# A change to a kernel

A Trainium2 kernel in raw Bass. Each change is traced through the code before it is run; then its result is given, and at the end why.

## The inputs

From the reference program:

~~~python
D_MODEL = 2048
BATCH = 1
SEQ = 256
DEPTH = 1
DEC_BATCH = 8
DEC_SEQ = 8
PAST_LEN = 2048
PAGE_SIZE = 128
N_META = 16
MIX_WIDTH = D_MODEL
GLA_WIDTH = MIX_WIDTH // 2
GLA_HEADS = 4
GLA_DV = GLA_WIDTH // GLA_HEADS
GLA_DK = GLA_DV // 2
GLA_KEY_WIDTH = GLA_HEADS * GLA_DK
GLA_RANK = 16
GLA_GATE_NORM = 16.0
GLA_CHUNK = 64
S5_WIDTH = MIX_WIDTH - GLA_WIDTH
S5_GROUP = 16
S5_GROUPS = S5_WIDTH // S5_GROUP
S5_STATE = 64
N_GROUPS = 4
EXPERTS_PER_GROUP = 8
N_EXPERTS = N_GROUPS * EXPERTS_PER_GROUP
EXPERT_HIDDEN = D_MODEL // 4
TOP_K = 2
EXPERT_BLOCK = 128
EPS = 1e-6
IN_COLS = 2 * GLA_KEY_WIDTH + 2 * GLA_WIDTH + GLA_RANK + S5_WIDTH
kernel_name = 'hymba_gla_s5_hmoe_step'
~~~

The reference program's inputs, by name, type and shape:

~~~text
x_prompt: float32 [1, 256, 2048]
x_sample: float32 [8, 8, 2048]
state_gla: float32 [1, 8, 4, 128, 256]
state_s5_re: float32 [1, 8, 64, 64]
state_s5_im: float32 [1, 8, 64, 64]
meta: float32 [16, 2048]
g_mix: float32 [1, 2048]
w_in: float32 [1, 2048, 4112]
w_gk2: float32 [1, 16, 512]
b_gk: float32 [1, 512]
g_gla: float32 [1, 4, 256]
lam_re: float32 [1, 64, 64]
lam_im: float32 [1, 64, 64]
log_dt: float32 [1, 64]
s5_b_re: float32 [1, 64, 64, 16]
s5_b_im: float32 [1, 64, 64, 16]
s5_c_re: float32 [1, 64, 16, 64]
s5_c_im: float32 [1, 64, 16, 64]
d_skip: float32 [1, 64, 16]
w_glu: float32 [1, 1024, 1024]
b_glu: float32 [1, 1024]
w_out: float32 [1, 2048, 2048]
g_ffn: float32 [1, 2048]
w_rg: float32 [1, 2048, 4]
b_rg: float32 [1, 4]
w_re: float32 [1, 4, 2048, 8]
b_re: float32 [1, 4, 8]
w_gate: float32 [1, 32, 2048, 512]
w_up: float32 [1, 32, 2048, 512]
w_down: float32 [1, 32, 512, 2048]
g_final: float32 [2048]
~~~

## The kernel

This version passes the check below. Parts that the changes do not touch are left out, as marked.

~~~python
import math
from contextlib import ExitStack
import concourse.bass as bass
from concourse import mybir
F32 = mybir.dt.float32
I32 = mybir.dt.int32
U32 = mybir.dt.uint32
BF16 = mybir.dt.bfloat16
ALU = mybir.AluOpType
ACT = mybir.ActivationFunctionType
AX = mybir.AxisListType
D = 2048
KT = D // 128
# ... lines 14 to 32 left out
SPC = CL // DSEQ
NG, EPG, NE, HID = 4, 8, 32, 512
CAP = 32
EPR = 4
SLOTS = EPR * CAP
NA = 2 * TO
NOVF = (NA - 1) // (CAP + 1)
NROUND = NE // EPR
GPAD = 8
NL = GPAD + NE
NOP = (NOVF + EPR - 1) // EPR
EPS = 1e-6
# ... lines 45 to 50 left out
NO_ROW = 4096
# ... lines 52 to 94 left out
def build(nc, A):
    ctx = ExitStack()
    with ctx:
# ... lines 98 to 100 left out
        ps = ctx.enter_context(nc.psum_tensor("ps", [128, 8, 512], F32))
# ... lines 102 to 130 left out
        xr = arena[0:XT_ROWS, at_v:at_v + 3 * D].rearrange("p (t d) -> p t d", t=3)
# ... lines 132 to 146 left out
        Psel = r.take(3, SLOTS)
        slot = r.take(SLOTS)
# ... lines 149 to 151 left out
        fold, slotL = r.take(128), r.take(128)
        Psel2 = Region(arena, r.at, 384).take(3, SLOTS)
        hsel, gfinX = r.take(512), r.take(512)
        xrow0 = Region(arena, at_c + D, D).take(D)
        yq = Region(arena, at_c + D, 512).take(512)
        xcol, wrow, wq, rowf, rowc = r.take(1), r.take(1), r.take(1), r.take(1), r.take(1)
        row_p, row_s = r.take(1).bitcast(I32), r.take(1).bitcast(I32)
        ssq, slotq, slot3 = r.take(4), r.take(1), r.take(1)
        fold2, x4h = r.take(2, CAP), r.take(EPR)
        r = Region(arena, at_b + D, SIZE_B - D)
        xT = r.take(KT, SLOTS)
        GUs = r.take(HID)
        Hs = r.take(4, CAP)
        HT = r.take(4, CAP)
        xrow = r.take(D)
        diag = Region(arena, r.at - D, D).take(3, 4, 128)
# ... lines 168 to 170 left out
        Os = r.take(D)
        slotB, ewtB = r.take(2, TO), r.take(2, TO)
        Wh, Wsel = r.take(2, TO), r.take(TO)
        row_scale, tok = r.take(128), r.take(3, 2)
# ... lines 175 to 213 left out
        hrow = Region(arena, at_d, 6144).take(3, D)
        hn = Region(arena, at_d + 6144, 6144).take(3, D)
# ... lines 216 to 237 left out
        gfin = Region(arena, at_x2, 2688).take(D)
        xT2 = Region(arena, at_x2, 2688).take(KT, SLOTS)
        next_first = [arena[:, at_x2:at_x2 + 2048], xrow]
        Wsel3 = Region(arena, at_x2 + D, 640).take(TO)
        Os3 = xrow[:, 0:512]
        hlT = Region(arena, at_x2, 2688).take(6, 128)
        r = Region(arena, at_x2 + D, 640)
# ... lines 245 to 252 left out
        ovexp = r.take(EPR * NOP).bitcast(I32)
        novf = r.take(1).bitcast(I32)
        ssum = r.take(16)
# ... lines 256 to 258 left out
        sloti = r.take(SLOTS).bitcast(I32)
        r = Region(arena, at_b + D + 2 * TO, KT * SLOTS - 2 * TO)
# ... lines 261 to 271 left out
        logT = Region(arena, at_b + D, 2 * TO).take(2, TO, parts=NL)
        r = Region(arena, at_b + D + KT * SLOTS, HID + 4 * CAP + 4 * CAP)
        ovcmp = r.take(EPR * NOP, NE)
        ovf = r.take(EPR * NOP)
# ... lines 276 to 360 left out
        weights_used = sem("weights_used")
# ... lines 362 to 368 left out
        gu_copied = sem("gu_copied")
        gu_turned = sem("gu_turned")
        silu_ready = sem("silu_ready")
        hid_ready = sem("hid_ready")
# ... lines 373 to 378 left out
        last_added = sem("last_added")
# ... lines 380 to 382 left out
        fin_ss = [sem(f"fin_ss{t}") for t in range(3)]
        fin_rstd = [sem(f"fin_rstd{t}") for t in range(3)]
# ... lines 385 to 388 left out
        wq_ready = sem("wq_ready")
        rowf_ready = sem("rowf_ready")
# ... lines 391 to 401 left out
        TR = [128, 128, 64]
# ... lines 403 to 414 left out
        hn_rows = nc.dram_tensor("hn_rows", (TO, D), F32, kind="Internal").ap()
        def gate_up(i):
            return ps[:, 1, 256 * (i % 2):256 * (i % 2) + 256].rearrange("p (k x t) -> p k x t", k=4, x=2)
# ... lines 418 to 421 left out
        def _(sp):
# ... lines 423 to 491 left out
            def expert_weights(e, first, pieces, fine=False):
                step = 1 if fine else 2
                for j in pieces[::step]:
# ... lines 495 to 501 left out
                    if first is not None:
                        sp.wait_ge(weights_used, 12 * first + (used - 12))
# ... lines 504 to 558 left out
            with sp.Fori(3, NE - EPR) as e:
                expert_weights(e, e, range(12))
            with sp.If(n_over > 0):
                with sp.Fori(0, NOP) as o:
                    for i in range(EPR):
                        e = sp.value_load(ovexp[0:1, bass.ds(EPR * o + i, 1)], min_val=0, max_val=NE - 1)
                        expert_weights(e, EPR * o + (NE - EPR + i), range(12))
                sp.nop()
            for i in range(EPR):
                order = [0, 2, 1, 3, 4, 6, 5, 7, 8, 9, 10, 11] if i == EPR - 1 else range(12)
                expert_weights(NE - EPR + i, EPR * n_over + (NE - EPR + i), order, i == EPR - 1)
            outs = [A["y_prompt"][0, 0:128, :], A["y_prompt"][0, 128:256, :], A["y_sample"].rearrange("b t d -> (b t) d")]
            for t in range(3):
                sp.wait_ge(fin_ready, t + 1)
                sp.dma_start(outs[t], hn[0:TR[t], t, :]).then_inc(y_stored, 16)
            sp.wait_ge(y_scattered, 32)
        @block.gpsimd
        def _(pool):
# ... lines 577 to 774 left out
            st(gp.memset(ssum, 1.0))
            st(gp.iota(sloti, pattern=[[1, SLOTS]], base=0, channel_multiplier=0))
            st(gp.iota(slotpi, pattern=[[0, 1]], base=0, channel_multiplier=1))
            st(gp.iota(toki, pattern=[[-128, 3]], base=NO_ROW, channel_multiplier=-1))
# ... lines 779 to 787 left out
            st(gp.tensor_copy(tok[:, :, 0], toki))
            st.sync()
            pool.sem_inc(rconst, 1)
            for x in range(2):
                st(gp.tensor_tensor(fold2[:, x], ident[:, 2 * CAP * x:2 * CAP * x + CAP],
                                    ident[:, 2 * CAP * x + CAP:2 * CAP * x + 2 * CAP], ALU.add))
            st(gp.tensor_copy(slotL.rearrange("p (x s) -> p x s", x=4), bc(sloti[:, SLOTS - CAP:SLOTS].unsqueeze(1), 1, 4)))
            st(gp.tensor_scalar(slotq, slotp, float(SLOTS * (NROUND - 1)), None, ALU.add))
            st(gp.tensor_tensor(x4h, hmask, iota32[:, 0:EPR], ALU.mult))
            st.sync()
            st(gp.tensor_scalar(slotL, slotL, float(SLOTS * (NROUND - 1)), None, ALU.add))
            st(gp.tensor_tensor(fold.rearrange("p (x s) -> p x s", x=4), bc(fold2[:, 0:1], 1, 4), bc(fold2[:, 1:2], 1, 4),
# ... lines 800 to 804 left out
            st(gp.tensor_scalar(slot3, xcol, -float(CAP), float(2 * CAP), ALU.mult, ALU.add))
# ... lines 806 to 812 left out
            for x in range(4):
                pool.dma_start(gfinX[CAP * x:CAP * x + CAP], A["g_final"][512 * x:512 * x + 512]
                               .rearrange("(a d) -> a d", a=1).broadcast_to([CAP, 512])).then_inc(gains_loaded, 16)
# ... lines 816 to 841 left out
        def _(act):
# ... lines 843 to 849 left out
            def load_table(func):
                st.sync()
                st(sc.activation(warm, ident[0:1, 0:1], func))
            load_table(ACT.Exp)
# ... lines 854 to 858 left out
            load_table(ACT.Sqrt)
            def square(t):
# ... lines 861 to 863 left out
                ejunk = arena[0:XT_ROWS, D * (t % 2):D * (t % 2) + D]
                sc.activation(ejunk, xr[:, t, :], ACT.Square, accum_out=xss[0:XT_ROWS, t:t + 1]).then_inc(xn_sq, 1)
            def root(t):
                act.wait_ge(xn_rstd, 2 * t + 1)
                sc.activation(xss[0:XT_ROWS, t:t + 1], xss[0:XT_ROWS, t:t + 1], ACT.Sqrt).then_inc(xn_sqrt, 1)
# ... lines 869 to 871 left out
            load_table(ACT.Exp)
# ... lines 873 to 994 left out
            for p in range(len(TILES)):
# ... lines 996 to 1018 left out
                if TILES[p] == ("glu", 5):
                    act.wait_ge(o_sqrt, 1)
                    sc.activation(gss[:, 0:NCH - 1], gss[:, 0:NCH - 1], ACT.Sqrt).then_inc(o_sqrt, 1)
# ... lines 1022 to 1035 left out
            load_table(ACT.Sqrt)
            act.wait_ge(stores, 6 * 16)
            for i in range(8):
                for t in range(3):
# ... lines 1040 to 1042 left out
                    sc.activation(hjunk[0:TR[t]], hrow[0:TR[t], t, 256 * i:256 * i + 256], ACT.Square,
                                  accum_out=ssp[0:TR[t], t, i:i + 1]).then_inc(h_ss, 1)
# ... lines 1045 to 1050 left out
            sc.activation(hss[:, 0:3], hss[:, 0:3], ACT.Sqrt).then_inc(h_rstd, 1)
            def scale_h(t):
                sc.activation(hn[0:TR[t], t, :], hrow[0:TR[t], t, :], ACT.Copy, scale=tok[0:TR[t], t, 1:2])\
                  .then_inc(hn_ready, 1)
            load_table(ACT.Exp)
            for i in range(2):
                act.wait_ge(ex_in, i + 1)
                x_ = (x4.rearrange("p t g -> p (t g)"), x1.rearrange("p t g -> p (t g)"))[i]
                sc.activation(x_, x_, ACT.Exp).then_inc(ex_out, 1)
            def expert(m, i, inputs, last=False, ending=False):
                n = EPR * m + i
                if isinstance(n, int) and n == 0:
                    act.wait_ge(small_done, 1)
                act.wait_ge(gu_turned, n + 1)
                sc.activation(Hs, gate_up(i)[:, :, 0, :], ACT.Silu).then_inc(silu_ready, 1)
                if last:
                    return
                first = isinstance(m, int) and m == 0
                if first and i == 0:
                    return
                act.wait_ge(weights_used, 12 * (n + 1))
                if ending:
                    sc.activation(Os3[0:64], ps[0:64, 6, :], ACT.Copy).then_inc(out_a, 2)
                    return
                if not first:
                    act.wait_ge(sc_done, 6 * m)
                for i_ in (0, 1) if first and i == 1 else (i,):
                    for x in range(2):
                        sc.activation(Os[CAP * i_:CAP * i_ + CAP, 512 * x:512 * x + 512],
                                      ps[CAP * x:CAP * x + CAP, 6 + i_ % 2, :], ACT.Copy).then_inc(out_a, 1)
# ... lines 1081 to 1084 left out
            load_table(ACT.Silu)
            expert(0, 0, 0)
            expert(0, 1, None)
            act.wait_ge(h_rstd, 3)
            for t in range(3):
                scale_h(t)
            expert(0, 2, None)
            expert(0, 3, 1)
            n_over = act.value_load(novf[0:1, 0:1], min_val=0, max_val=NOP)
            with act.Fori(1, NROUND - 1) as m:
                expert(m, 0, None)
                expert(m, 1, None)
                expert(m, 2, None)
                expert(m, 3, m + 1)
            with act.If(n_over > 0):
                with act.Fori(0, NOP) as o:
                    expert(o + (NROUND - 1), 0, o + (NROUND - 1))
                    for i in range(1, EPR):
                        expert(o + (NROUND - 1), i, None)
                act.nop()
            def token_root(t):
                act.wait_ge(last_added, 2 * (t + 1))
                sc.activation(hn[0:TR[t], t, :], hrow[0:TR[t], t, :], ACT.Square, accum_out=ssum[0:TR[t], 8 + t:9 + t])\
                  .then_inc(fin_rstd[t], 1)
                act.wait_ge(fin_ss[t], 1)
                sc.activation(ssum[0:TR[t], 8 + t:9 + t], ssum[0:TR[t], 8 + t:9 + t], ACT.Sqrt).then_inc(fin_rstd[t], 1)
            m_last = n_over + (NROUND - 1)
            expert(m_last, 0, m_last)
            copy_gains((0, 1, 2, 3))
            expert(m_last, 1, None)
            expert(m_last, 2, None, False, True)
            load_table(ACT.Sqrt)
# ... lines 1117 to 1126 stand in the diff
            act.wait_ge(yq_root, 1)
            sc.activation(ssq[:, 1:2], ssq[:, 1:2], ACT.Sqrt).then_inc(yq_root, 1)
        @block.vector
        def _(dve):
            ve = nc.vector
            st = Steps(dve, dve_steps)
            def mean(t):
                v = xss[0:XT_ROWS, t:t + 1]
                dve.wait_ge(xn_sq, t + 1)
                ve.tensor_scalar(v, v, 1.0 / D, EPS, ALU.mult, ALU.add).then_inc(xn_rstd, 1)
            def inverse(t):
                dve.wait_ge(xn_sqrt, t + 1)
                ve.reciprocal(rstd_x[0:XT_ROWS, t, :], bc(xss[0:XT_ROWS, t:t + 1], 1, 128)).then_inc(xn_rstd, 1)
            def part(n):
                t, g = n // 4, n % 4
                dve.wait_ge(xn_turned, n + 1)
                ve.tensor_tensor(xnT[:, 4 * g:4 * g + 4, XT_ROWS * t:XT_ROWS * t + XT_ROWS],
                                 ps[:, XB[n % 4], 0:4 * XT_ROWS].rearrange("p (k t) -> p k t", k=4),
                                 bc(gmix[:, 4 * g:4 * g + 4].unsqueeze(2), 2, XT_ROWS), ALU.mult).then_inc(xn_ready, 1)
            def normalise(g):
                if g < 3:
                    dve.wait_ge(raw_read, g + 1)
                else:
                    dve.wait_ge(proj_done, 1)
                x = xnT[:, 4 * g:4 * g + 4, :]
                ve.tensor_tensor(x, x, bc(rstd_row.unsqueeze(1), 1, 4), ALU.mult).then_inc(xn_ready, 1)
            dve.wait_ge(ldt_loaded, 16)
            ve.tensor_copy(ldt_x, bc(ldt_ld.unsqueeze(2), 2, P)).then_inc(ldt_spread, 1)
            dve.wait_ge(arg_ready, 1)
# ... lines 1156 to 1412 left out
            ve.tensor_scalar(g10, g10, 1.0 / DV, EPS, ALU.mult, ALU.add).then_inc(o_sqrt, 1)
# ... lines 1414 to 1442 left out
            for t in range(3):
                st(ve.tensor_reduce(hss[0:TR[t], t:t + 1], ssp[0:TR[t], t, :], AX.X, ALU.add))
            st.sync()
            ve.tensor_scalar(hss[:, 0:3], hss[:, 0:3], 1.0 / D, EPS, ALU.mult, ALU.add).then_inc(h_rstd, 1)
# ... lines 1447 to 1449 left out
            ve.reciprocal(tok[:, :, 1], hss[:, 0:3]).then_inc(h_rstd, 1)
# ... lines 1451 to 1457 left out
            for t in range(3):
                rr = slice(0, TR[t])
                st(ve.scalar_tensor_tensor(out=Lg[rr, t, :], in0=ps[rr, 4, NL * t:NL * t + NL], scalar=tok[rr, t, 1:2],
# ... lines 1461 to 1495 left out
            st(ve.tensor_scalar(u2[2], u2[0], CAP - 0.5, None, ALU.is_ge))
            st(ve.scalar_tensor_tensor(out=u2[3], in0=eid, scalar=float(CAP), in1=u2[0], op0=ALU.mult, op1=ALU.add))
            st.sync()
            st(ve.scalar_tensor_tensor(out=u2[4], in0=u2[2], scalar=float(NO_ROW), in1=u2[3], op0=ALU.mult, op1=ALU.add))
# ... lines 1500 to 1502 left out
            for t in range(3):
                dve.wait_ge(p_half, t + 1)
                ve.scalar_tensor_tensor(out=Psel[:, t], in0=slot, scalar=u2[4][:, t, 1:2], in1=Psel2[:, t],
# ... lines 1506 to 1508 left out
            st(ve.tensor_scalar(t32[0], cnt, 1.0, 1.0 / CAP, ALU.max, ALU.mult))
            st.sync()
            st(ve.tensor_scalar(t32[1], t32[0], -(CAP + 1) / (2.0 * CAP), MAGIC, ALU.add, ALU.add))
# ... lines 1512 to 1523 left out
            ve.tensor_scalar(rowid, ps[:, 1, 0:1], -1.0, float(NO_ROW), ALU.mult, ALU.add).then_inc(row_known, 1)
# ... lines 1525 to 1536 left out
            st(ve.tensor_scalar(u2[1], u2[1], float(NE - 1), float(CAP), ALU.add, ALU.mult))
# ... lines 1538 to 1544 left out
            st(ve.tensor_tensor(ovcmp[0:1], bc(ovc[0:1, :].unsqueeze(1), 1, EPR * NOP),
                                bc(iota32[0:1, 0:EPR * NOP].unsqueeze(2), 2, NE), ALU.is_le))
# ... lines 1547 to 1556 left out
            def to_diagonals():
                for t in range(3):
                    for k in range(4):
                        src = (destf, ewt)[k // 2][0:TR[t], t, k % 2:k % 2 + 1]
                        ve.tensor_scalar(diag[0:TR[t], t, k, 0:TR[t]], ident[0:TR[t], 0:TR[t]], src, None, ALU.mult)\
# ... lines 1562 to 1566 left out
            def way_back(m, column=slotp):
# ... lines 1568 to 1572 left out
                else:
                    dve.wait_ge(whalf, m)
                    ve.tensor_scalar(slotp, slotp, float(SLOTS), None, ALU.add).then_inc(wstep, 1)
                    dve.wait_ge(wstep, m)
                    dve.wait_ge(wsel_ready, m)
                    dve.wait_ge(sc_done, 6 * m)
                ve.scalar_tensor_tensor(out=Wh, in0=slotB, scalar=column, in1=ewtB, op0=ALU.is_equal, op1=ALU.mult)\
                    .then_inc(whalf, 1)
                dve.wait_ge(whalf, m + 1)
                ve.tensor_tensor(Wsel, Wh[:, 0], Wh[:, 1], ALU.add).then_inc(wsel_ready, 1)
            def add_part(m, i, last=False):
                t, j = i // 2, i % 2
                b_ = 4 - 2 * j
                dve.wait_ge(sc_done, 6 * m + i + (7 if last else 1))
                d_ = hrow[0:TR[t], t, 1024 * j:1024 * j + 1024]
                ve.tensor_tensor(d_, d_, ps[0:TR[t], b_:b_ + 2, :].rearrange("p b c -> p (b c)"), ALU.add)\
                    .then_inc(last_added if last else sc_added, 1)
            def expert(m, i, inputs, ahead=None, sel=None, column=slotp, ending=False):
                n, first = EPR * m + i, isinstance(m, int) and m == 0
                back, start, late = i == 0 and not first, first and not i, first and i == 1
                if i == 0 and inputs is not None:
                    x_parts(inputs, xT if first else xT2)
                    if sel is not None and not start:
                        select(sel)
                if back:
                    if ahead is not None:
                        name_row(ahead)
                    add_part(m - 1, 0)
                    add_part(m - 1, 1)
                if ending:
                    for x in range(4):
# ... lines 1604 to 1612 stand in the diff
                    add_part(m - 1, 2)
                    add_part(m - 1, 3)
                if i and inputs is not None:
                    x_parts(inputs)
                dve.wait_ge(silu_ready, n + 1)
                ve.tensor_tensor(HT, Hs, gate_up(i)[:, :, 1, :], ALU.mult)\
                    .then_inc(hid_ready, 1)
# ... lines 1620 to 1625 stand in the diff
                    way_back(m, column)
                elif sel is not None and not start:
                    select(sel)
                if start:
                    return
# ... lines 1631 to 1636 stand in the diff
                for i_ in (0, 1) if late else (i,):
                    for x in range(2, 4):
                        ve.tensor_copy(Os[CAP * i_:CAP * i_ + CAP, 512 * x:512 * x + 512],
                                       ps[CAP * x:CAP * x + CAP, 6 + i_ % 2, :]).then_inc(out_b, 1)
                if late:
                    spread_copies()
                    name_row(ahead)
                    way_back(m, column)
            def name_row(m):
                dve.wait_ge(rows_named, m + 1)
                ve.tensor_scalar(row_scale, ident, ps[:, 3, 1:2], None, ALU.mult)
                ve.tensor_scalar(rowid, ps[:, 3, 0:1], -1.0, float(NO_ROW), ALU.mult, ALU.add).then_inc(row_known, 1)
            def scale_rows(i):
                x = xrow0.rearrange("p (c k) -> p c k", k=KT)[:, :, 4 * i:4 * i + 4]
                ve.tensor_scalar(x, x, ps[:, 1, 1:2], None, ALU.mult).then_inc(rows_scaled, 1)
            def x_parts(m, to=xT):
                first = isinstance(m, int) and m == 0
                if first:
                    dve.wait_ge(rows_loaded, 16)
                    scale_rows(0)
                    scale_rows(1)
                for i in range(4):
                    if first and 1 <= i < 3:
                        scale_rows(i + 1)
                    dve.wait_ge(x_turned, 4 * m + i + 1)
                    ve.tensor_tensor(to[:, 4 * i:4 * i + 4], ps[:, 2 + i % 2, :].rearrange("p (k t) -> p k t", k=4),
                                     bc(gT[:, 4 * i:4 * i + 4].unsqueeze(2), 2, SLOTS), ALU.mult)\
                      .then_inc((xT_a, xT_b)[i % 2], 1)
            def select(m):
                dve.wait_ge(p_ready, 3 * m)
                ve.tensor_scalar(slot, slot, float(SLOTS), None, ALU.add).then_inc(p_step, 1)
                dve.wait_ge(p_step, m)
                for t in range(3):
                    ve.tensor_scalar(Psel[:, t], slot, destf[:, t, 0:1], None, ALU.is_equal).then_inc(p_half, 1)
                dve.wait_ge(p_half, 3 * m + 3)
                for t in range(3):
                    ve.scalar_tensor_tensor(out=Psel[:, t], in0=slot, scalar=destf[:, t, 1:2], in1=Psel[:, t],
                                            op0=ALU.is_equal, op1=ALU.add).then_inc(p_ready, 1)
            expert(0, 0, 0, None, 1)
            expert(0, 1, None, 1)
            expert(0, 2, None)
            expert(0, 3, 1, None, 2)
            dve.wait_ge(hn_ready, 3)
            n_over = dve.value_load(novf[0:1, 0:1], min_val=0, max_val=NOP)
            with dve.Fori(1, NROUND - 1) as m:
                expert(m, 0, None, m + 1)
                expert(m, 1, None)
                expert(m, 2, None)
                expert(m, 3, m + 1, None, m + 2)
            dve.wait_ge(whalf, NROUND - 1)
            st(ve.tensor_scalar(slotp, slotp, float(SLOTS), None, ALU.add))
            st.sync()
            with dve.If(n_over > 0):
                with dve.Fori(0, NOP) as o:
                    expert(o + (NROUND - 1), 0, o + NROUND, None, o + (NROUND + 1))
                    for i in range(1, EPR):
                        expert(o + (NROUND - 1), i, None)
                dve.nop()
            def last_norm(t):
                rr = slice(0, TR[t])
                x_ = ssum[rr, 8 + t:9 + t]
                dve.wait_ge(fin_rstd[t], 1)
                ve.tensor_scalar(x_, x_, 1.0 / D, EPS, ALU.mult, ALU.add).then_inc(fin_ss[t], 1)
                dve.wait_ge(fin_rstd[t], 2)
                ve.reciprocal(ssum[rr, 12 + t:13 + t], x_).then_inc(fin_ss[t], 1)
                dve.wait_ge(fin_ss[t], 2)
                ve.scalar_tensor_tensor(out=hn[rr, t, :], in0=hrow[rr, t, :], scalar=ssum[rr, 12 + t:13 + t],
                                        in1=gfin[rr], op0=ALU.mult, op1=ALU.mult).then_inc(fin_ready, 1)
            m_last = n_over + (NROUND - 1)
            dve.wait_ge(rconst, 2)
            expert(m_last, 0, None, None, None, slotq)
            dve.wait_ge(wsel_ready, m_last + 1)
            ve.tensor_reduce(wrow, Wsel, AX.X, ALU.add).then_inc(wrow_ready, 1)
            ve.scalar_tensor_tensor(out=Wh, in0=slotB, scalar=slot3, in1=ewtB, op0=ALU.is_equal, op1=ALU.mult)\
                .then_inc(whalf, 1)
            dve.wait_ge(whalf, m_last + 2)
            ve.tensor_tensor(Wsel3, Wh[:, 0], Wh[:, 1], ALU.add).then_inc(wsel_ready, 1)
            expert(m_last, 1, None)
            dve.wait_ge(p_ready, 3 * (m_last + 2))
            for t in range(3):
                ve.tensor_scalar(Psel[:, t], slotL, destf[:, t, 0:1], None, ALU.is_equal).then_inc(p_half, 1)
            dve.wait_ge(p_half, 3 * (m_last + 3))
            for t in range(3):
                ve.scalar_tensor_tensor(out=Psel[:, t], in0=slotL, scalar=destf[:, t, 1:2], in1=Psel[:, t],
                                        op0=ALU.is_equal, op1=ALU.add).then_inc(p_ready, 1)
            expert(m_last, 2, None, None, None, slotp, True)
            n = EPR * m_last + (EPR - 1)
            for x in range(6):
# ... lines 1725 to 1731 stand in the diff
            dve.wait_ge(rowf_ready, 1)
            ve.tensor_tensor(rowf, rowf, xcol, ALU.add).then_inc(rowf_ready, 1)
            dve.wait_ge(rowf_ready, 2)
            ve.tensor_copy(row_p, rowf).then_inc(rows_ready, 1)
            ve.tensor_scalar(rowc, rowf, 4.0 * SEQ, 4.0 * NO_ROW, ALU.is_lt, ALU.mult).then_inc(rowf_ready, 1)
            dve.wait_ge(rowf_ready, 3)
# ... lines 1738 to 1749 stand in the diff
            ve.scalar_tensor_tensor(out=yq, in0=ps[:, 7, :], scalar=wq, in1=hsel, op0=ALU.mult, op1=ALU.add)\
                .then_inc(yq_ready, 1)
            dve.wait_ge(yq_folded, 1)
            ve.tensor_scalar(ssq[:, 1:2], ps[:, 1, 2:3], 1.0 / D, EPS, ALU.mult, ALU.add).then_inc(yq_root, 1)
            dve.wait_ge(yq_root, 2)
            ve.reciprocal(ssq[:, 2:3], ssq[:, 1:2]).then_inc(yq_root, 1)
            dve.wait_ge(yq_root, 3)
            dve.wait_ge(yq_ss, 1)
            dve.wait_ge(gains_loaded, 7 * 16)
            ve.scalar_tensor_tensor(out=yq, in0=yq, scalar=ssq[:, 2:3], in1=gfinX, op0=ALU.mult, op1=ALU.mult)\
                .then_inc(yq_final, 1)
        @block.tensor
        def _(pe):
            te = nc.tensor
            pe.wait_ge(ident_made, 1)
            pe.wait_ge(lam_loaded, 32)
            for r_ in range(2):
                te.transpose(ps[:, 4, NJ * r_:NJ * r_ + NJ], lam_ld[:, r_, :], ident[0:NJ, 0:NJ])
            pe.wait_ge(ldt_spread, 1)
            te.transpose(ps[:, 4, 2 * NJ:3 * NJ], ldt_x.rearrange("j g p -> j (g p)"), ident[0:NJ, 0:NJ]).then_inc(prm_turned, 1)
            def repeat_turns(count):
                for k in range(count):
                    te.transpose(ps[:, 7, 0:XT_ROWS], xr[:, 1, k % KT:D:KT], ident[0:XT_ROWS, 0:XT_ROWS])
            for n in range(12):
                t, g = n // 4, n % 4
                pe.wait_ge(x_loaded[t], (64, 32, 96)[t])
                if n >= 4:
                    pe.wait_ge(xn_ready, n - 3)
                for k in range(4):
                    mm = te.transpose(ps[:, XB[n % 4], XT_ROWS * k:XT_ROWS * k + XT_ROWS],
                                      xr[:, t, 4 * g + k:D:KT], ident[0:XT_ROWS, 0:XT_ROWS])
# ... lines 1781 to 1867 left out
            def gla_back(c):
# ... lines 1869 to 1879 left out
                if c:
                    te.matmul(ps[:, 6, 0:DV], PTm[c % 2], Vn[c % 2], start=True, stop=False, skip_group_check=True)
                    for s_ in range(SPC if sample else 1):
                        for h_ in range(H):
# ... lines 1884 to 1886 left out
                            last = s_ == (SPC if sample else 1) - 1
                            mm = te.matmul(ps[rows, 6, 0:DV], lhs, rhs, start=False, stop=last, skip_group_check=True)
# ... lines 1889 to 2034 left out
            for t in range(3):
                mm = te.transpose(ps[0:TR[t], 4, NL * t:NL * t + NL], logT[:, 0, 128 * t:128 * t + TR[t]], ident[0:NL, 0:NL])
# ... lines 2037 to 2039 left out
            for t in range(4):
                for t2 in range(min(t + 1, 3)):
                    mm = te.matmul(ps[:, 4, NE * t:NE * t + NE], (tri16 if t2 == t else ones16)[0:TR[t2]], M01[0:TR[t2], t2, :],
# ... lines 2043 to 2045 left out
            def gather(m):
# ... lines 2047 to 2050 left out
                for i in range(4):
# ... lines 2052 to 2055 left out
                    for k in range(4):
                        for t in range(3):
                            mm = te.matmul(ps[:, 2 + i % 2, SLOTS * k:SLOTS * (k + 1)], hn[0:TR[t], t, 4 * i + k:D:KT],
                                           Psel[0:TR[t], t, :], start=(t == 0), stop=(t == 2))
                    mm.then_inc(x_turned, 1)
            def name_first_rows():
                for t in range(3):
                    pe.wait_ge(p_ready, t + 1)
                    mm = te.matmul(ps[:, 1, 0:2], Psel[0:TR[t], t, :], tok[0:TR[t], t, :], start=(t == 0), stop=(t == 2))
# ... lines 2065 to 2067 left out
            def name_rows(m):
                pe.wait_ge(p_ready, 3 * (m + 1))
                for t in range(3):
                    mm = te.matmul(ps[:, 3, 0:2], Psel[0:TR[t], t, :], tok[0:TR[t], t, :], start=(t == 0), stop=(t == 2))
                mm.then_inc(rows_named, 1)
            def turn_rows(m, quarters=range(4)):
# ... lines 2074 to 2076 left out
                for i in quarters:
# ... lines 2078 to 2083 left out
                    for k in range(4):
                        out = ps[:, 2 + i % 2, SLOTS * k:SLOTS * (k + 1)]
                        if first:
                            mm = te.transpose(out, xrow0[:, 4 * i + k:D:KT], ident)
                        else:
                            mm = te.matmul(out, xrow[:, 4 * i + k:D:KT], row_scale, start=True, stop=True)
                    mm.then_inc(x_turned, 1)
            def spread():
                pe.wait_ge(diag_ready, 12)
                for k in range(4):
# ... lines 2094 to 2096 left out
                    for t in range(3):
                        mm = te.matmul(ps[:, 4 + k, 128 * t:128 * t + TR[t]], ones[0:TR[t], :],
                                       diag[0:TR[t], t, k, 0:TR[t]], start=True, stop=True)
                    if k % 2:
                        mm.then_inc(spread_done, 1)
            def add_back(m, i):
                t, j = i // 2, i % 2
                if i == 0:
                    pe.wait_ge(out_a, 2 * EPR * (m + 1))
                    pe.wait_ge(out_b, 2 * EPR * (m + 1))
# ... lines 2107 to 2109 left out
                for x in range(2):
                    mm = te.matmul(ps[0:TR[t], 4 - 2 * j + x, :], Wsel[:, 128 * t:128 * t + TR[t]],
                                   Os[:, 1024 * j + 512 * x:1024 * j + 512 * x + 512], start=True, stop=True)
                mm.then_inc(sc_done, 1)
            def add_back_pair(m, i):
                t, j = i // 2, i % 2
                if i == 0:
                    pe.wait_ge(gfin_ready, 4)
                    pe.wait_ge(sc_added, 6 * m)
                    pe.wait_ge(out_a, 2 * EPR * m + 4)
                    pe.wait_ge(out_b, 2 * EPR * m + 4)
                    pe.wait_ge(wsel_ready, m + 1)
                elif t == 1:
                    pe.wait_ge(sc_added, 6 * m + i - 1)
                for x in range(2):
                    mm = te.matmul(ps[0:TR[t], 4 - 2 * j + x, :], Wsel[0:2 * CAP, 128 * t:128 * t + TR[t]],
                                   Os[0:2 * CAP, 1024 * j + 512 * x:1024 * j + 512 * x + 512], start=True, stop=True)
                mm.then_inc(sc_done, 1)
            def add_back_third(m, i):
                t, j = i // 2, i % 2
                if i == 0:
                    pe.wait_ge(out_a, 2 * EPR * m + 6)
                    pe.wait_ge(out_b, 2 * EPR * m + 6)
                    pe.wait_ge(wsel_ready, m + 2)
                if i < 2:
                    pe.wait_ge(sc_added, 6 * m + 5 + i)
                else:
                    pe.wait_ge(last_added, i - 1)
                for x in range(2):
                    g = slice(CAP * (2 * j + x), CAP * (2 * j + x) + CAP)
                    mm = te.matmul(ps[0:TR[t], 4 - 2 * j + x, :], Wsel3[g, 128 * t:128 * t + TR[t]], Os3[g, :],
                                   start=True, stop=True)
                mm.then_inc(sc_done, 1)
            def take_rows(m):
                pe.wait_ge(p_ready, 3 * (m + 3))
                for t in range(3):
                    te.matmul(ps[:, 1, 0:1], Psel[0:TR[t], t, :], tok[0:TR[t], t, 0:1], start=(t == 0), stop=(t == 2))
                pe.wait_ge(wrow_ready, 1)
                pe.wait_ge(rconst, 2)
                te.matmul(ps[:, 1, 1:2], fold[SLOTS - CAP:SLOTS, :], wrow[SLOTS - CAP:SLOTS], start=True, stop=True)\
                  .then_inc(rows_named, 1)
                pe.wait_ge(last_added, 6)
                for t in range(3):
                    for x in range(4):
                        mm = te.matmul(ps[CAP * x:CAP * x + CAP, 6, :], Psel[0:TR[t], t, CAP * x:CAP * x + CAP],
                                       hrow[0:TR[t], t, 512 * x:512 * x + 512], start=(t == 0), stop=(t == 2))
                mm.then_inc(hsel_done, 1)
            def spread_gains(quarters):
                pe.wait_ge(gains_loaded, 7 * 16)
                for x in quarters:
                    if x >= 2:
                        pe.wait_ge(gfin_ready, x - 1)
                    te.matmul(ps[:, 2 + x % 2, :], ones[CAP * x:CAP * x + 1, :], gfinX[CAP * x:CAP * x + 1, :],
                              start=True, stop=True).then_inc(gains_spread, 1)
            def expert(m, i, inputs, ahead=None, turned=None, over=False, ending=False):
                n, first = EPR * m + i, isinstance(m, int) and m == 0
                rows, xt = m if turned is None else turned, xT2 if over else xT
                back = i == 0 and not first
                start = first and not i
                late = first and i == 1
                last = ending and i == EPR - 1
                if start:
                    name_first_rows()
                    turn_rows(0, range(2))
                else:
                    if over and i == 0:
                        gather(rows)
                    pe.wait_ge(xT_a, 2 * rows + 2)
                    pe.wait_ge(xT_b, 2 * rows + 2)
                for q in range(4):
                    if start:
                        pe.wait_ge((xT_a, xT_b)[q % 2], q // 2 + 1)
# ... lines 2182 to 2189 stand in the diff
                    elif last or late or (first and i == 2 and q == 1):
                        loads = (3 if q == 1 else 2) if last else n
                        pe.wait_ge(piece_loaded[2 * q - 1], 16 * loads)
                        pe.wait_ge(piece_loaded[2 * q + 1], 16 * loads)
                    for k in range(2):
                        if ending and i == 2 and q == 3 and k == 1:
                            pe.wait_ge(sc_added, 6 * m + 4)
                        for x in range(4):
                            up, at = x // 2, 2 * k + x % 2
                            mm = te.matmul(ps[CAP * x:CAP * x + CAP, 0, :], xt[:, 4 * q + at, CAP * i:CAP * i + CAP],
                                           (next_first[up] if late and q == 0 else wpiece[4 * (q // 2) + 2 * up + q % 2])
                                           [:, HID * at:HID * at + HID],
                                           start=(q == 0 and k == 0), stop=(q == 3 and k == 1))
                        if k == 1:
                            mm.then_inc(weights_used, 2)
                    if start and q < 2:
                        turn_rows(0, range(2 + q, 3 + q))
                    if back and q == 1:
                        if ahead is not None:
                            name_rows(ahead)
                        add_back(m - 1, 0)
                        if ahead is not None:
                            pe.wait_ge(row_known, ahead + 1)
                        add_back(m - 1, 1)
                    if ending and i == 1 and q in (1, 2):
                        pe.wait_ge(sc_added, 6 * m)
                        spread_gains((2 * q - 2, 2 * q - 1))
# ... lines 2217 to 2225 stand in the diff
                elif i and inputs is not None:
                    turn_rows(inputs)
                pe.wait_ge(gu_copied, n + 1)
                if start:
                    pe.wait_ge(rconst, 2)
                for k in range(4):
                    at = 256 * (i % 2) + 2 * CAP * k
# ... lines 2233 to 2238 stand in the diff
                pe.wait_ge(hid_ready, n + 1)
                if first and i == 2:
                    pe.wait_ge(spread_copied, 2)
                if not first or i >= 2:
                    pe.wait_ge(out_a, 2 * (n - 1))
                    pe.wait_ge(out_b, 2 * (n - 1))
                for k in range(4):
                    if k % 2 == 0:
                        pe.wait_ge(piece_loaded[8 + k], 16 * (n + 1))
                    elif last or (late and k == 3):
                        pe.wait_ge(piece_loaded[8 + k], 32 if last and k == 3 else 16)
                    for x in range(4):
                        mm = te.matmul(ps[CAP * x:CAP * x + CAP, 6 + i % 2, :], HT[:, k, :],
# ... lines 2252 to 2257 stand in the diff
            expert(0, 0, 0)
            expert(0, 1, None, 1)
            expert(0, 2, None)
            expert(0, 3, 1)
            pe.wait_ge(small_done, 1)
            n_over = pe.value_load(novf[0:1, 0:1], min_val=0, max_val=NOP)
            with pe.Fori(1, NROUND - 1) as m:
                expert(m, 0, None, m + 1)
                expert(m, 1, None)
                expert(m, 2, None)
                expert(m, 3, m + 1)
            with pe.If(n_over > 0):
                with pe.Fori(0, NOP) as o:
                    for i in range(EPR):
                        expert(o + (NROUND - 1), i, None, None, o + NROUND, True)
                pe.nop()
            for i in range(EPR):
                expert(n_over + (NROUND - 1), i, None, None, NROUND - 1, False, True)
            pe.wait_ge(yq_ss, 1)
            te.matmul(ps[:, 1, 2:3], fold, ssq[:, 0:1], start=True, stop=True).then_inc(yq_folded, 1)
_INS = ["x_prompt", "x_sample", "state_gla", "state_s5_re", "state_s5_im", "meta", "g_mix", "w_in", "w_gk2", "b_gk",
        "g_gla", "lam_re", "lam_im", "log_dt", "s5_b_re", "s5_b_im", "s5_c_re", "s5_c_im", "d_skip", "w_glu", "b_glu",
        "w_out", "g_ffn", "w_rg", "b_rg", "w_re", "b_re", "w_gate", "w_up", "w_down", "g_final"]
_OUTS = {"y_prompt": (1, 256, 2048), "y_sample": (8, 8, 2048), "new_gla_prompt": (1, 1, 4, 128, 256),
         "new_s5_re_prompt": (1, 1, 64, 64), "new_s5_im_prompt": (1, 1, 64, 64), "new_gla_sample": (1, 8, 4, 128, 256),
         "new_s5_re_sample": (1, 8, 64, 64), "new_s5_im_sample": (1, 8, 64, 64)}
def kernel(**inputs):
    import numpy as _np
    import concourse.bacc as _bacc
# ... lines 2287 to 2299 left out
~~~

## The check

Each version is built for the chip and then run in the instruction-level simulator with its race detector on. The run must end, and the outputs must be finite and agree with the reference within bounds. A version can fail by a data race, a semaphore race, a deadlock, NaN or inf, wrong values, a read of memory that it has not written, or a refusal by the build. The simulator fills memory that was never written with NaN and refuses most reads of bytes that still belong to an earlier tile.

## Change 1, to the kernel above

~~~diff
--- before.py
+++ after.py
@@ -1117,10 +1117,10 @@
             for t in range(3):
                 token_root(t)
             load_table(ACT.Silu)
+            expert(m_last, 3, None, True)
+            load_table(ACT.Sqrt)
             act.wait_ge(hsel_done, 1)
             sc.activation(hsel, ps[:, 6, :], ACT.Copy).then_inc(hsel_copied, 1)
-            expert(m_last, 3, None, True)
-            load_table(ACT.Sqrt)
             act.wait_ge(yq_ready, 1)
             act.wait_ge(sc_done, 6 * m_last + 12)
             sc.activation(Os[:, 0:512], yq, ACT.Square, accum_out=ssq[:, 0:1]).then_inc(yq_ss, 1)
@@ -1604,9 +1604,6 @@
                         add_part(m, x)
                 dve.wait_ge(weights_used, 12 * n + 8)
                 ve.tensor_copy(GUs, ps[:, 0, :]).then_inc(gu_copied, 1)
-                if ending:
-                    add_part(m, 4)
-                    add_part(m, 5)
                 if start:
                     select(sel)
                 if back:
@@ -1620,6 +1617,8 @@
                 if back:
                     add_part(m - 1, 4)
                     add_part(m - 1, 5)
+                if ending:
+                    add_part(m, 4)
                 if late:
                     to_diagonals()
                 elif back:
@@ -1631,6 +1630,7 @@
                 dve.wait_ge(weights_used, 12 * (n + 1))
                 if ending:
                     ve.tensor_copy(Os3[64:128], ps[64:128, 6, :]).then_inc(out_b, 2)
+                    add_part(m, 5)
                     return
                 if not first:
                     dve.wait_ge(sc_done, 6 * m)
@@ -1725,7 +1725,13 @@
                 add_part(m_last, x, True)
             dve.wait_ge(gfin_ready, 4)
             last_norm(0)
+            dve.wait_ge(weights_used, 12 * n + 8)
+            ve.tensor_copy(GUs, ps[:, 0, :]).then_inc(gu_copied, 1)
             last_norm(1)
+            dve.wait_ge(silu_ready, n + 1)
+            ve.tensor_tensor(HT, Hs, gate_up(EPR - 1)[:, :, 1, :], ALU.mult)\
+                .then_inc(hid_ready, 1)
+            last_norm(2)
             dve.wait_ge(rows_named, NROUND + 1)
             ve.tensor_copy(wq, ps[:, 1, 1:2]).then_inc(wq_ready, 1)
             ve.tensor_scalar(rowf, ps[:, 1, 0:1], -4.0, 4.0 * NO_ROW, ALU.mult, ALU.add).then_inc(rowf_ready, 1)
@@ -1738,12 +1744,6 @@
             ve.tensor_tensor(rowc, rowc, rowf, ALU.add).then_inc(rowf_ready, 1)
             dve.wait_ge(rowf_ready, 4)
             ve.tensor_scalar(row_s, rowc, -4.0 * SEQ, None, ALU.add).then_inc(rows_ready, 1)
-            last_norm(2)
-            dve.wait_ge(weights_used, 12 * n + 8)
-            ve.tensor_copy(GUs, ps[:, 0, :]).then_inc(gu_copied, 1)
-            dve.wait_ge(silu_ready, n + 1)
-            ve.tensor_tensor(HT, Hs, gate_up(EPR - 1)[:, :, 1, :], ALU.mult)\
-                .then_inc(hid_ready, 1)
             dve.wait_ge(hsel_copied, 1)
             dve.wait_ge(wq_ready, 1)
             dve.wait_ge(weights_used, 12 * (n + 1))
@@ -2182,8 +2182,6 @@
                     if last and q < 3:
                         add_back_third(m, 2 * q)
                         add_back_third(m, 2 * q + 1)
-                    if last and q == 2:
-                        take_rows(m)
                     if q % 2 == 0:
                         pe.wait_ge(piece_loaded[2 * q], 16 * (n + 1))
                         pe.wait_ge(piece_loaded[2 * q + 2], 16 * (n + 1))
@@ -2217,9 +2215,6 @@
                     if ending and i == 2 and q == 1:
                         for x in range(4):
                             add_back_pair(m, x)
-                    if ending and i == 2 and q == 3:
-                        add_back_pair(m, 4)
-                        add_back_pair(m, 5)
                 if back:
                     add_back(m - 1, 2)
                     add_back(m - 1, 3)
@@ -2233,6 +2228,10 @@
                     mm = te.matmul(ps[:, 1, at:at + 2 * CAP], GUs[:, k:HID:4], fold2.rearrange("p x t -> p (x t)"),
                                    start=True, stop=True)
                 mm.then_inc(gu_turned, 1)
+                if last:
+                    take_rows(m)
+                if ending and i == 2:
+                    add_back_pair(m, 4)
                 if back:
                     add_back(m - 1, 4)
                     add_back(m - 1, 5)
@@ -2252,6 +2251,8 @@
                                        (next_down[k] if late else wpiece[8 + k])[:, 512 * x:512 * x + 512],
                                        start=(k == 0), stop=(k == 3))
                     mm.then_inc(weights_used, 1)
+                if ending and i == 2:
+                    add_back_pair(m, 5)
                 if late:
                     spread()
                     name_rows(ahead)
~~~

### Trace

1. Hunks in order.
 - ACT: `expert(m_last, 3, None, True)` and the Sqrt load move ahead of the `hsel_done` wait and the bank 6 copy.
 - DVE expert: `add_part(m, 4)` moves to after `hid_ready`, and `add_part(m, 5)` to after the `Os3` copy (`sc_added`, banks 4-5 and 2-3).
 - DVE tail: the GUs copy, the HT multiply and `last_norm(2)` move ahead of the reads of `ps[:, 1, 0:2]`.
 - PE: `take_rows(m)` moves from q == 2 to after the fold matmuls (banks 1 and 6). `add_back_pair` 4 goes after the fold and 5 after the down matmuls.

2. ACT order. Could ACT wait for something that needs `hsel_copied`? Silu needs `gu_turned` n+1. PE needs `gu_copied` n+1, which DVE gives after `last_norm(0)`. `last_norm(0)` needs `fin_rstd[0]` from `token_root(0)`, earlier on ACT. The DVE wait on `hsel_copied` comes after the HT multiply. `take_rows` waits for nothing from the hsel copy. No cycle here.

3. Pairs 4 and 5, with M = m_last. PE passes q == 3, k == 1 once `sc_added` >= 6M+4, supplied by the four `add_part(m, x)`. After the fold, pair 4 overwrites banks 4-5, whose pair 2 was consumed within those 6M+4, and raises `sc_done` to 6M+5. DVE issues HT, then `add_part(m, 4)`, whose wait is `6 * m + i + 1` = 6M+5: met. PE gets `hid_ready`, runs the down matmuls and issues pair 5, giving `sc_done` 6M+6. DVE copies Os3 first, then waits for 6M+6: met. Banks 2-3 were drained of pair 3 by the 6M+4 wait.

4. Third adds. `add_back_third` 0 and 1 wait `sc_added` 6M+5 and 6M+6. Both arrive, since DVE ends expert 2 with `add_part(m, 5)`. Before pair 5, does anything overwrite `Os[0:64]`? The ending copies go to Os3, in `xrow`; the ACT square into Os waits `sc_done` 6M+12. Closed.

5. Buffers of the last expert. GUs is rewritten after `weights_used` 12n+8, on PE after expert 2's fold, so that fold has read it. HT is rewritten after `silu_ready` n+1, which follows `gu_turned` n+1, itself after expert 2's down matmuls on PE, where matmuls complete in program order. Both close.

6. Bank 6. `take_rows` writes it after `last_added` 6. The Os3 copies read it earlier, and the first third add waited `out_a` and `out_b` at 8M+6. Expert 3's down matmuls use bank 7. Closed.

7. Bank 1. For i = 3, `gate_up(3)` is `ps[:, 1, 256:512]` on all four quadrants. The fold ends with `mm.then_inc(gu_turned, 1)`. ACT then wakes on `gu_turned` n+1 and reads `gate_up(i)[:, :, 0, :]`; DVE reads `gate_up(EPR - 1)[:, :, 1, :]` after `silu_ready`. PE's next instruction is now `take_rows`, which writes `ps[:, 1, 0:1]` and `ps[:, 1, 1:2]`, the same bank and the same 128 partitions. Does one of its waits put those writes after the reads?
 - `p_ready` 3*(m+3): raised by DVE before expert 2, already met.
 - `wrow_ready` 1: raised before `expert(m_last, 1, None)`, already met.
 - `rconst` 2: from the setup, and awaited by DVE before the tail.
 - `last_added` 6 stands after both bank 1 writes. It is also already met, because DVE issued six `add_part(m_last, x, True)` ahead of the GUs copy that released the fold.
 The `hid_ready` wait, which would cover Silu and HT, comes after `take_rows`. Nothing orders the bank 1 writes against Silu.

8. Do disjoint columns rescue it? Columns 0-1 and 256-511 share no bytes. But the Trainium skill's page on PSUM says that a TensorE write and a ScalarE or VectorE read of one bank and quadrant at the same time is `PSUM_COLLISION`, even at disjoint columns, and asks for semaphores by bank × quadrant. The quadrants do not differ here.

9. Was this covered before? `take_rows` ran at q == 2 of the last expert, after expert 2's `hid_ready` and so after its bank 1 reads. DVE then read `ps[:, 1, 0:2]` ahead of the GUs copy, whose `gu_copied` gated the next bank 1 fold. Both fences went with the moves. The split copies of bank 6, ACT on 0:64 and DVE on 64:128, keep quadrants apart, unlike this new pair.

10. Later bank 1 reads: `wq` and `rowf` wait `rows_named` NROUND+1 and follow HT on DVE. The final fold into column 2 follows `yq_ss`, after those reads. Both are ordered.

11. Weighing: waits all resolve and the arithmetic is unchanged. The fault is the unordered TensorE write into bank 1 beside ACT's Silu read; the write is issued directly after the increment that releases ACT, so overlap is likely. The DVE HT read is exposed in the same way, with less chance. Forecast: the race detector reports a PSUM bank conflict in bank 1 during the last expert.

Verdict before the run: it fails with a data race (chance of passing: 8 in 100).

### Result

The version deadlocked.

~~~text
DeadlockException: Deadlock detected!
simulate(): machine quiescent with 19 timeline(s) still parked — deadlock:
  core 0 I-1008: parked on SemWait { wait: SyncWait { sync_type: semaphore, id: 247, ant_name: Some("rows_ready"), wait_mode: sem_ge_imm, wait_value: Some(2), wait_reg: None }, receive_overhead_ns: 8 }
  core 0 I-1980: parked on SemWait { wait: SyncWait { sync_type: semaphore, id: 236, ant_name: Some("fin_ss2"), wait_mode: sem_ge_imm, wait_value: Some(1), wait_reg: None }, receive_overhead_ns: 8 }
  core 0 I-3698: parked on SemWait { wait: SyncWait { sync_type: semaphore, id: 219, ant_name: Some("silu_ready"), wait_mode: sem_ge_reg, wait_value: None, wait_reg: Some("DVE_tmp_3695") }, receive_overhead_ns: 7 }
[cut]
~~~

## Trying a fix

ACT's I-1980 is parked on `fin_ss2` >= 1, a wait of `token_root(2)`. DVE's I-3698 is parked on `silu_ready` at a register count, the tail's `dve.wait_ge(silu_ready, n + 1)`. The first increment of `fin_ss[2]` comes from `last_norm(2)`, which change 1 places after that wait. ACT gives the last `silu_ready` in `expert(m_last, 3, None, True)`, after `token_root(2)`. Each waits for the other; step 2 followed only `last_norm(0)`. I-1008, parked on `rows_ready` >= 2, follows from DVE's stop. The message is cut after these three. A repair can issue `last_norm(2)` before the Silu wait. The bank 1 hazard of step 7 remains as well: `take_rows` needs the `hid_ready` fence.

~~~diff
--- before.py
+++ after.py
@@ -1729,8 +1729,8 @@
             ve.tensor_copy(GUs, ps[:, 0, :]).then_inc(gu_copied, 1)
             last_norm(1)
+            last_norm(2)
             dve.wait_ge(silu_ready, n + 1)
             ve.tensor_tensor(HT, Hs, gate_up(EPR - 1)[:, :, 1, :], ALU.mult)\
                 .then_inc(hid_ready, 1)
-            last_norm(2)
             dve.wait_ge(rows_named, NROUND + 1)
             ve.tensor_copy(wq, ps[:, 1, 1:2]).then_inc(wq_ready, 1)
@@ -2229,6 +2229,4 @@
                                    start=True, stop=True)
                 mm.then_inc(gu_turned, 1)
-                if last:
-                    take_rows(m)
                 if ending and i == 2:
                     add_back_pair(m, 4)
@@ -2237,4 +2235,6 @@
                     add_back(m - 1, 5)
                 pe.wait_ge(hid_ready, n + 1)
+                if last:
+                    take_rows(m)
                 if first and i == 2:
                     pe.wait_ge(spread_copied, 2)
~~~

`last_norm(2)` now needs only `token_root(2)`, whose inputs are already complete, so ACT reaches Silu and DVE reaches HT. `take_rows` follows `hid_ready`, hence both bank 1 reads, and its own waits are met by then; DVE awaits `rows_named` only after HT. No count changes. The remaining risk is an ordering in a left-out line, such as the scatter setup on Pool or the weight waits on SP. That risk looks small. Chance of passing: 87 in 100.

The patched version passed the check.

The run confirms that the patched version ends and passes; it was not run on a chip. The patch cures the deadlock. It adds somewhat more order than that needs: the whole of `last_norm(2)` now precedes HT, though only its first increment was missing. `take_rows` no longer overlaps Silu and HT. "`take_rows` needs the `hid_ready` fence" is too strong: its former place at q == 2 was also safe. No run tested that hunk alone.

## Why change 1 failed

The deciding rule is in the code: each engine meets its waits in program order, and no other printed instruction can supply the first `fin_ss[2]` or the last `silu_ready`. Before the change, the whole of `last_norm(2)` stood ahead of DVE's wait for Silu, so ACT could finish its third root first. A chip would hang too (not run); the Trainium skill's page on debugging hangs names an unsatisfiable set of semaphore waits as a cause.

The trace in hindsight. Step 2 went wrong at "No cycle here": ACT must also pass `token_root(1)` and `token_root(2)` before Silu. The printed loop `for t in range(3): token_root(t)`, set beside the moved tail, was enough to show it. Step 11's "waits all resolve" repeats the error.

Step 7's "ACT then wakes on `gu_turned` n+1" is false in this version: ACT is parked in `token_root(2)`, so the last Silu and HT never read bank 1, and the predicted conflict cannot come first. Step 9's "Both fences went with the moves" is too wide: PE still passes expert 2's `hid_ready` before `take_rows`, and what is missing is an order against expert 3's reads.

The missing order that steps 7 to 9 describe would be real once the cycle is gone, but no run showed it. The patched version supplies that order, so its pass does not show what the detector would have reported without it.

To carry over. When an increment is moved behind a wait on another engine, follow that engine's program up to the instruction that meets the wait, every trip of its loops included, and check that none of its waits on the way needs the moved increment.
